# A change to a kernel

A Trainium2 kernel in Tile. Each change is traced through the code before it is run; then its result is given, and at the end why.

## The inputs

From the reference program:

~~~python
D_MODEL = 1024
BATCH = 1
SEQ = 2048
DEPTH = 1
N_MEM = 256
CONV_WIDTH = D_MODEL // 2
CONV_KERNEL = 31
RET_WIDTH = D_MODEL - CONV_WIDTH
RET_HEADS = 4
RET_HEAD_DIM = RET_WIDTH // RET_HEADS
RET_CHUNK = 128
ROPE_BASE = 10000.0
IN_COLS = 2 * CONV_WIDTH + 4 * RET_WIDTH
SPLITS = (CONV_WIDTH, 2 * CONV_WIDTH, 2 * CONV_WIDTH + RET_WIDTH,
          2 * CONV_WIDTH + 2 * RET_WIDTH, 2 * CONV_WIDTH + 3 * RET_WIDTH)
XATTN_HEADS = 4
XATTN_HEAD_DIM = D_MODEL // XATTN_HEADS
D_FF = 4 * D_MODEL
LN_EPS = 1e-5
DN_ALPHA = (2.0 * DEPTH) ** 0.25
DN_BETA = (8.0 * DEPTH) ** -0.25
kernel_name = "deepnorm_conformer_retention_hybrid"
_first_inputs = setup_inputs
_narrow_inputs = setup_inputs
~~~

The reference program's inputs, by name, type and shape:

~~~text
x: float32 [1, 2048, 1024]
mem: float32 [1, 256, 1024]
w_in: float32 [1, 1024, 3072]
conv_w: float32 [1, 31, 512]
conv_b: float32 [1, 512]
conv_ln_g: float32 [1, 512]
conv_ln_b: float32 [1, 512]
ret_gn_g: float32 [1, 512]
ret_gn_b: float32 [1, 512]
w_out: float32 [1, 1024, 1024]
ln1_g: float32 [1, 1024]
ln1_b: float32 [1, 1024]
w_xq: float32 [1, 1024, 1024]
w_xk: float32 [1, 1024, 1024]
w_xv: float32 [1, 1024, 1024]
w_xo: float32 [1, 1024, 1024]
ln2_g: float32 [1, 1024]
ln2_b: float32 [1, 1024]
w_up: float32 [1, 1024, 4096]
w_down: float32 [1, 4096, 1024]
ln3_g: float32 [1, 1024]
ln3_b: float32 [1, 1024]
~~~

## The kernel

This version passes the check below. Parts that the changes do not touch are left out, as marked.

~~~python
import math
from contextlib import ExitStack
import numpy as np
import concourse.bass as bass
import concourse.tile as tile
from concourse import mybir
from concourse.masks import make_identity
from concourse._compat import with_exitstack
F32 = mybir.dt.float32
F32R = mybir.dt.float32r
AF = mybir.ActivationFunctionType
ALU = mybir.AluOpType
PSUM = bass.MemoryType.PSUM
P = 128
D = 1024
S = 2048
KT = D // P
T = 1024
NH = S // T
CW = 512
TAPS = 31
HEADS = 4
HD = 128
NMEM = 256
XH = 4
DFF = 4096
FT = DFF // P
NBLK = FT // 4
EPS = 1e-5
ALPHA = 2.0 ** 0.25
BUFS = {"V": 3, "W": 1, "X": 16, "Ya": 10, "Yb": 6, "Z": 8, "R": 4, "B": 2, "Ha": 2, "Hb": 3, "Hc": 3}
@with_exitstack
def hybrid_layer(ctx: ExitStack, tc: tile.TileContext, a: dict, out: bass.AP):
    nc = tc.nc
    sp = nc.sync
    ordered = {"pe": False, "rest": False}
    def follow(ins, other):
        tc.add_manual_dep(ins.ins, other.ins.name,
                          mybir.DependencyInfo(mybir.DependencyClass.NoSync, mybir.DependencyReason.DATA),
                          reason="order as written")
    class Engine:
        def __init__(self, eng, kind):
            self.eng, self.kind, self.last = eng, kind, None
        def __getattr__(self, name):
            fn = getattr(self.eng, name)
            def op(*args, **kw):
                ins = fn(*args, **kw)
                if ordered[self.kind]:
                    if self.last is not None:
                        follow(ins, self.last)
                    self.last = ins
                return ins
            return op
    pe = Engine(nc.tensor, "pe")
    dve, act, pool = (Engine(e, "rest") for e in (nc.vector, nc.scalar, nc.gpsimd))
    scratch = ctx.enter_context(tc.tile_pool(name="scratch", bufs=1, space=bass.MemoryType.DRAM))
    cu_d = scratch.tile([4, P, S], F32, name="cu_d")
    rt_d = scratch.tile([4, P, S], F32, name="rt_d")
    x1_d = scratch.tile([S, D], F32, name="x1_d")
    x2_d = scratch.tile([S, D], F32, name="x2_d")
    xo_d = [scratch.tile([P, 7, 4, 512], F32, name=f"xo_d{h}") for h in range(NH)]
    h_d = [[scratch.tile([P, 2, 2, 2, 512], F32, name=f"h_d{h}_{b}") for b in range(NBLK)] for h in range(NH)]
    wdo_d = [[scratch.tile([P, 2, 512], F32, name=f"wdo_d{f}_{i}") for i in range(7)] for f in range(FT // 2)]
    const = ctx.enter_context(tc.tile_pool(name="const", bufs=1))
    small = ctx.enter_context(tc.tile_pool(name="small", bufs=4))
    slots = ctx.enter_context(tc.tile_pool(name="slots", bufs=1))
    psum = ctx.enter_context(tc.tile_pool(name="psum", bufs=1, space=PSUM))
    def sb(tag, shape, name, dtype=F32):
        return slots.tile(shape, dtype, name=name, tag=tag, bufs=BUFS[tag])
    def pp(name, cols=512):
        return psum.tile([P, cols], F32, name=name, tag="p", bufs=3)
    def pt_(name):
        return psum.tile([P, 512], F32, name=name, tag="t", bufs=1)
    def psm(name, cols=512):
        return psum.tile([P, cols], F32, name=name, tag="s", bufs=2)
    def pw(name):
        return psum.tile([P, 512], F32, name=name, tag="w", bufs=2)
    last_load = [None]
    def load(dst, src):
        i = sp.dma_start(dst, src)
        if last_load[0] is not None:
            follow(i, last_load[0])
        last_load[0] = i
        return i
    ident = const.tile([P, P], F32, name="ident")
    make_identity(nc, ident)
    eps_t = const.tile([P, 1], F32, name="eps_t")
    pool.memset(eps_t, EPS)
    mhalf = const.tile([P, 4], F32, name="mhalf")
    pool.memset(mhalf, -0.5)
    def matmul(ps, lhsT, rhs, start, stop, **kw):
        pe.matmul(ps, lhsT=lhsT, rhs=rhs, start=start, stop=stop, **kw)
    def transpose(dst, src):
        pe.transpose(dst, src, ident)
    def passes(ps, lhi, llo, rhi, rlo, first, last, **kw):
        matmul(ps, lhi, rhi, first, False, **kw)
        matmul(ps, lhi, rlo, False, False, **kw)
        matmul(ps, llo, rhi, False, last, **kw)
    def run(units, hooks):
        hooks = sorted(hooks, key=lambda q: q[0])
        for i, unit in enumerate(units):
            while hooks and hooks[0][0] <= i:
                hooks.pop(0)[1]()
            unit()
        for _, fn in hooks:
            fn()
    def lo_pool(lo, raw, hi):
        shape = raw.shape
        if len(shape) == 2 and shape[1] > 512:
            for o in range(0, shape[1], 512):
                lo_pool(lo[:, o:o + 512], raw[:, o:o + 512], hi[:, o:o + 512])
        elif len(shape) == 3 and shape[1] * shape[2] > 512:
            for o in range(0, shape[1], shape[1] // 2):
                q = slice(o, o + shape[1] // 2)
                pool.tensor_tensor(lo[:, q, :], raw[:, q, :], hi[:, q, :].bitcast(F32), op=ALU.subtract)
        else:
            pool.tensor_tensor(lo, raw, hi.bitcast(F32), op=ALU.subtract)
    def lo_dve(lo, raw, hi):
        dve.tensor_tensor(lo, raw, hi.bitcast(F32), op=ALU.subtract)
    def half_stats(src, st, i):
        if st is None:
            st = small.tile([P, 2, 6], F32, name="st", tag="st")
        dve.bn_stats(st[:, i, :], src[:, i * 512:(i + 1) * 512])
        return st
    def mean_rstd(src, width, st=None):
        n = width // 512
        if st is None:
            for i in range(n):
                st = half_stats(src, st, i)
        mv = small.tile([P, 2], F32, name="mv", tag="mv")
        dve.bn_aggr(mv, st[:, :n, :])
        rs = small.tile([P, 1], F32, name="rs", tag="rs")
        pool.tensor_tensor(rs, mv[:, 1:2], eps_t, op=ALU.add)
        pool.tensor_tensor(rs, rs, mhalf[:, :1], op=ALU.pow)
        return mv, rs
    def norm(z, st=None):
        norm_late(z, st)()
    def norm_late(z, st=None):
        mv, rs = mean_rstd(z, D, st)
        nb = small.tile([P, 1], F32, name="nb", tag="nb")
        pool.tensor_scalar(nb, mv[:, 0:1], rs, -1.0, op0=ALU.mult, op1=ALU.mult)
        return lambda: act.activation(z, z, AF.Identity, scale=rs, bias=nb)
    def affine(z, g, b, dst, cut=512):
        for eng, sl in ((dve, slice(0, cut)), (pool, slice(cut, 1024)))[:1 if cut == D else 2]:
            eng.tensor_tensor(z[:, sl], z[:, sl], g[:, sl], op=ALU.mult)
            eng.tensor_tensor(z[:, sl], z[:, sl], b[:, sl], op=ALU.add)
        return sp.dma_start(dst, z)
    def layer_norm(z, g, b, dst):
        norm(z)
        return affine(z, g, b, dst)
    def layer_norm_last(z, g, b, dst, st):
        mv, rs = mean_rstd(z, D, st)
        nb = small.tile([P, 1], F32, name="nb", tag="nb")
        pool.tensor_scalar(nb, mv[:, 0:1], rs, -1.0, op0=ALU.mult, op1=ALU.mult)
        sl = slice(704, 1024)
        act.activation(z[:, sl], z[:, sl], AF.Identity, scale=rs, bias=nb)
        pool.tensor_tensor(z[:, sl], z[:, sl], g[:, sl], op=ALU.mult)
        pool.tensor_tensor(z[:, sl], z[:, sl], b[:, sl], op=ALU.add)
        for q in (slice(0, 352), slice(352, 704)):
            dve.scalar_tensor_tensor(z[:, q], z[:, q], mv[:, 0:1], g[:, q], op0=ALU.subtract, op1=ALU.mult)
            dve.scalar_tensor_tensor(z[:, q], z[:, q], rs, b[:, q], op0=ALU.mult, op1=ALU.add)
            sp.dma_start(dst[:, q], z[:, q])
        act.dma_start(dst[:, sl], z[:, sl])
    convw = const.tile([P, 4, TAPS], F32, name="convw")
    convb = const.tile([P, 4], F32, name="convb")
    halo = const.tile([P, 4, TAPS - 1], F32, name="halo")
    mask = const.tile([P, P], F32, name="mask")
    vsc = const.tile([P, HEADS], F32, name="vsc")
    epsn = const.tile([P, HEADS], F32, name="epsn")
    gng = const.tile([P, HEADS], F32, name="gng")
    gnb = const.tile([P, HEADS], F32, name="gnb")
    def load_consts():
        load(convw, a["conv_w"])
        load(convb, a["conv_b"])
        load(mask, a["mask"])
        load(vsc, a["vsc"])
        load(epsn, a["epsn"])
        load(gng, a["ret_gn_g"])
        load(gnb, a["ret_gn_b"])
        dve.tensor_scalar(convw, convw, 0.5, None, op0=ALU.mult)
        dve.tensor_scalar(gng, gng, 0.5, None, op0=ALU.mult)
        dve.tensor_scalar(gnb, gnb, 0.5, None, op0=ALU.mult)
    pending = []
    turn = [0]
    def pump(n):
        for _ in range(n):
            if not pending:
                return
            turn[0] += 1
            q = pending[turn[0] % min(2, len(pending))]
            q.pop(0)()
            if not q:
                pending.remove(q)
    def taps(n, units):
        return [((2 * i + 1) * units // (2 * n), lambda: pump(1)) for i in range(n)]
    def queue_conv(h, c, tb, u):
        state = {}
        o = tb * 512
        def first():
            state["acc"] = pw("cacc")
            dve.tensor_scalar(state["acc"], u[:, o:o + 512], convw[:, c, 0:1], convb[:, c:c + 1],
                              op0=ALU.mult, op1=ALU.add)
        def tap(k):
            dve.scalar_tensor_tensor(state["acc"], u[:, o + k:o + k + 512], convw[:, c, k:k + 1],
                                     state["acc"], op0=ALU.mult, op1=ALU.add)
        def last():
            tap(TAPS - 1)
            ev = sb("Z", [P, 512], "cev")
            act.copy(ev, state["acc"])
            t0 = h * T + o
            sp.dma_start(cu_d[c, :, t0:t0 + 512], ev)
# ... lines 212 to 214 left out
    def raw_ahead(upto):
        while fed[0] < min(upto, len(feed)):
            feed[fed[0]].append(feed[fed[0]][0]())
            fed[0] += 1
    def split_next():
        raw_ahead(fed[1] + 4)
        _, split, raw = feed[fed[1]]
        fed[1] += 1
        split(raw)
    def feed_x(h, tb, k):
        def go():
            raw = sb("R", [P, 2, 512], "xraw")
            t0 = h * T + tb * 512
            load(raw, a["xT"][:, k:k + 2, t0:t0 + 512])
            return raw
        def split(raw):
            hi = sb("X", [P, 2, 512], "xhi", F32R)
            lo = sb("X", [P, 2, 512], "xlo", F32R)
            act.copy(hi, raw)
            (lo_pool if h else lo_dve)(lo, raw, hi)
            xall.setdefault((h, tb), []).append((hi, lo))
        feed.append([go, split])
    def feed_w(i, k):
        def go():
            raw = sb("R", [P, 2, 384], "wraw")
            _, c, part = groups[i]
            load(raw, a["w_in"][c + 4 * part][:, k:k + 2, :])
            return raw
        def split(raw):
            hi = sb("Ya" if k < 6 else "Yb", [P, 2, 384], "whi", F32R)
            lo = sb("Ya" if k < 4 else "Yb", [P, 2, 384], "wlo", F32R)
            act.copy(hi, raw)
            lo_pool(lo, raw, hi)
            wq.setdefault(i, []).append((hi, lo))
        feed.append([go, split])
    def feed_out(k):
        def go():
            raw = sb("R", [P, D], "worw")
            load(raw, a["w_out"][k])
            return raw
        def split(raw):
            hi = sb("X", [P, D], "wohi", F32R)
            lo = sb("X", [P, D], "wolo", F32R)
            act.copy(hi, raw)
            (lo_dve if k < 4 and k % 2 else lo_pool)(lo, raw, hi)
            wout[k] = (hi, lo)
        feed.append([go, split])
    cd = [(1.0 - 2.0 ** (-5 - i)) ** P for i in range(HEADS)]
    states = sb("Z", [P, 2, HEADS, P], "states")
    later = []
    def stages():
        cur = later[:]
        later.clear()
        return cur
    def head_tile(h, hd, tt, wg, sg, gn, extra):
# ... lines 270 to 272 left out
        aux = sb("Hc", [P, 4, P], "aux")
        act.dma_start(aux[:, 0:2, :], a["rope"][gi])
        ps = pp("pjh", 384)
        def unit(k):
            xh, xl = xt[k // 2]
            wh, wl = wg[k // 2]
            passes(ps, xh[:, k % 2, tk], xl[:, k % 2, tk], wh[:, k % 2, :], wl[:, k % 2, :], k == 0, k == KT - 1)
        run([lambda k=k: unit(k) for k in range(KT)], stages() + extra + taps(2 if (h, hd) == (NH - 1, 3) and tt > 3 else 4 if tt else 2, 8))
        qk4 = ps[:, 0:256].rearrange("p (g s d) -> p g s d", g=2, s=2)
        rab = sb("Ha", [P, 512], "rab")
        def v4(t):
            return t.rearrange("p (g s d) -> p g s d", g=2, s=2)
        def tab(i):
            return aux[:, i, :].rearrange("p (s d) -> p s d", s=2).unsqueeze(1).broadcast_to([P, 2, 2, 64])
# ... lines 287 to 290 left out
        qkb = sb("Hb", [P, 512], "qkb")
# ... lines 292 to 296 left out
        if j == 0:
            gn["yr"] = sb("B", [P, 2, 512], "yr")
            gn["bst"] = small.tile([P, 4, 6], F32, name="bst", tag="bst")
            gn["mv"] = small.tile([P, 4, 2], F32, name="mv4", tag="mv4")
        yr, bst, mv4 = gn["yr"], gn["bst"], gn["mv"]
        ysb = yr[:, 0, :]
        def s1():
            pt = pt_("pt")
            transpose(pt[:, 0:P], qk[:, 0:P])
            transpose(pt[:, P:2 * P], qk[:, P:2 * P])
            act.copy(qkT, pt[:, 0:256])
            psW = psm("psW", P)
            matmul(psW, qk[:, P:2 * P], vt, True, True)
            if gi == 0:
                act.copy(new, psW)
            else:
                dve.scalar_tensor_tensor(new, old, cd[hd], psW, op0=ALU.mult, op1=ALU.add)
        def s2():
            psS = psm("psS", P)
            matmul(psS, qkT[:, P:2 * P], qkT[:, 0:P], True, True)
            dve.scalar_tensor_tensor(sT, psS, 1.0 / cd[hd], mask, op0=ALU.mult, op1=ALU.mult)
            later.append((2, s3))
        def s3():
# ... lines 320 to 328 left out
            rs4 = small.tile([P, 4], F32, name="rs4", tag="rs4")
# ... lines 330 to 332 left out
            later.append((1, s4))
        def s4():
            rs4 = gn["rs"]
            for i in range(4):
                y = ysb[:, i * P:(i + 1) * P]
                dve.tensor_scalar(y, y, mv4[:, i, 0:1], rs4[:, i:i + 1], op0=ALU.subtract, op1=ALU.mult)
            later.append((6, s5))
        def s5():
            pyt = pt_("pyt")
            for i in range(4):
                transpose(pyt[:, i * P:(i + 1) * P], ysb[:, i * P:(i + 1) * P])
            r = yr[:, 1, :]
            act.activation(r, pyt, AF.Identity, scale=gng[:, hd:hd + 1], bias=gnb[:, hd:hd + 1])
            tb = tt // 4
            pool.tensor_tensor(r, r, sg[:, tb * 512:(tb + 1) * 512], op=ALU.mult)
            t0 = h * T + tb * 512
            sp.dma_start(rt_d[hd, :, t0:t0 + 512], r)
        later.append((4, s1))
        later.append((8, s2))
    NT = S // P
    wout = {}
    def bcast(tag, names, width):
        t = sb(tag, [P, len(names), width], "bc_" + names[0])
        for i, n in enumerate(names):
            load(t[:, i, :], a[n].partition_broadcast(P))
        return [t[:, i, :] for i in range(len(names))]
    order = [4, 5, 6, 7, 0, 1, 2, 3]
    blk = {}
    ready = {}
    clgb = []
    def load_b(tt):
        if tt % 2 == 0:
            t0 = tt * P
            for nm, src in (("c", cu_d), ("r", rt_d)):
                blk[nm, tt] = blk[nm, tt + 1] = sb("Ya", [P, 4, 256], nm + "blk")
                load(blk[nm, tt], src[:, :, t0:t0 + 256].rearrange("c p t -> p c t"))
        xr = sb("Z", [P, D], "xr")
        load(xr, a["x"][tt * P:(tt + 1) * P, :])
        ready[tt] = [xr]
    def prep_b(tt, bank):
        cblk = blk.pop(("c", tt))
        tk = slice((tt % 2) * P, (tt % 2 + 1) * P)
        pt = bank("bt")
        for c in range(4):
            transpose(pt[:, c * P:(c + 1) * P], cblk[:, c, tk])
        ready[tt] += [pt, *mean_rstd(pt, CW)]
# ... lines 379 to 383 left out
        hhi = sb("Yb", [P, KT, P], "hhi", F32R)
        hlo = sb("Yb", [P, KT, P], "hlo", F32R)
        z = sb("Ha", [P, CW], "z")
        dve.scalar_tensor_tensor(z, pt, mv[:, 0:1], clg, op0=ALU.subtract, op1=ALU.mult)
        dve.scalar_tensor_tensor(z, z, rs, clb, op0=ALU.mult, op1=ALU.add)
        th = sb("Hb", [P, CW], "thb")
        act.activation(th, z, AF.Tanh, scale=0.5)
        act.copy(hhi[:, 4:8, :], rblk[:, :, tk])
        lo_pool(hlo[:, 4:8, :], rblk[:, :, tk], hhi[:, 4:8, :])
        def silu():
            dve.scalar_tensor_tensor(z, th, 1.0, z, op0=ALU.add, op1=ALU.mult)
        ready[tt] = [xr, hhi, hlo, z, silu]
    def prep_b2(tt):
        xr, hhi, hlo, z, _ = ready[tt]
        pb = psm("bt2")
        for c in range(4):
            transpose(pb[:, c * P:(c + 1) * P], z[:, c * P:(c + 1) * P])
        h2 = hhi[:, 0:4, :].rearrange("p c t -> p (c t)")
        l2 = hlo[:, 0:4, :].rearrange("p c t -> p (c t)")
        act.mul(h2, pb, 0.5)
        dve.scalar_tensor_tensor(l2, pb, 0.5, h2.bitcast(F32), op0=ALU.mult, op1=ALU.subtract)
    def out_b(tt, hooks):
        xr, hhi, hlo = ready.pop(tt)[:3]
        ps = [pp("po") for _ in range(2)]
        def unit(n, i):
            sl = slice(n * 512, (n + 1) * 512)
            k = order[i]
            whi, wlo = wout[k]
            passes(ps[n], hhi[:, k, :], hlo[:, k, :], whi[:, sl], wlo[:, sl], i == 0, i == KT - 1)
            if i == KT - 1:
                dve.scalar_tensor_tensor(xr[:, sl], xr[:, sl], ALPHA, ps[n], op0=ALU.mult, op1=ALU.add)
# ... lines 415 to 420 left out
    def load_cln():
        clgb.extend(bcast("Ya", ["conv_ln_g", "conv_ln_b"], CW))
        load_b(0)
    def tail_hooks(tt):
        hooks = {1: [(1, load_cln)], 5: [(1, lambda: prep_b(0, pp)), (7, lambda: prep_b1(0))],
                 6: [(3, lambda: ready[0][4]()), (5, lambda: load_b(1))], 7: [(1, lambda: prep_b2(0))]}
        return hooks.get(tt, [])
    mem = []
    def load_mem():
        for k in range(0, KT, 4):
            raw = sb("R", [P, 4, NMEM], "mraw")
            load(raw, a["memT"][:, k:k + 4, :])
            hi = sb("Ya", [P, 4, NMEM], "mhi", F32R)
            lo = sb("Ya", [P, 4, NMEM], "mlo", F32R)
            act.copy(hi, raw)
            lo_pool(lo, raw, hi)
            mem.append((hi, lo))
    def load_c(w, i, dve_lo, tag="Yb"):
        raw = sb("R", [P, D], "craw")
        load(raw, a[w][i])
        hi = sb(tag, [P, D], "chi", F32R)
        lo = sb(tag, [P, D], "clo", F32R)
        act.copy(hi, raw)
        (lo_dve if dve_lo else lo_pool)(lo, raw, hi)
        return hi, lo
    KP = range(0, KT, 2)
# ... lines 447 to 459 left out
    for _ in range(2 * len(KP)):
# ... lines 461 to 466 left out
            u = sb("Z", [P, TAPS - 1 + T], "u")
# ... lines 468 to 471 left out
            sg = sb("Z", [P, T], "sg")
            for tb in range(2):
                ps = [pp("pj") for _ in range(3)]
                th = sb("Z", [P, 2, 512], "th")
                o = TAPS - 1 + tb * 512
                def proj(j, k):
                    wh, wl = wg[k // 2]
                    xh, xl = xall[h, tb][k // 2]
                    w = slice(j * P, (j + 1) * P)
                    passes(ps[j], wh[:, k % 2, w], wl[:, k % 2, w], xh[:, k % 2, :], xl[:, k % 2, :],
                           k == 0, k == KT - 1)
# ... lines 483 to 486 left out
                def gate_u():
                    act.activation(th[:, 0, :], ps[1], AF.Tanh, scale=0.5)
                    dve.scalar_tensor_tensor(u[:, o:o + 512], th[:, 0, :], 1.0, ps[0], op0=ALU.add, op1=ALU.mult)
# ... lines 490 to 510 left out
    for tt in range(NT):
# ... lines 512 to 547 left out
                tl.append((sb("Z", [P, 4, NMEM], "thi", F32R), sb("Z", [P, 4, NMEM], "tlo", F32R)))
# ... lines 549 to 563 left out
                qk_t[fp, n] = (sb("X", [P, 2, 512], "qkh", F32R), sb("X", [P, 2, 512], "qkl", F32R))
# ... lines 565 to 576 left out
    def vo_tile(name):
        i = 2 * len(vo) + (name == "vol")
        return sb("Ya" if i < 10 else "Yb", [P, D], name, F32R)
# ... lines 580 to 583 left out
            raw = sb("R", [P, D], "oraw")
# ... lines 585 to 612 left out
    def d_load(tt):
        xr = sb("Z", [P, D], "xd")
        load(xr, x1_d[tt * P:(tt + 1) * P, :])
        stage[tt] = xr
    def d_in(tt, g):
        if g == 0:
            hi = sb("R", [P, KT, P], "dhi", F32R)
            lo = sb("R", [P, KT, P], "dlo", F32R)
# ... lines 621 to 626 left out
        hs = hi[:, g * 4:(g + 1) * 4, :].rearrange("p c t -> p (c t)")
        act.copy(hs, pt)
        lo_dve(lo[:, g * 4:(g + 1) * 4, :].rearrange("p c t -> p (c t)"), pt, hs)
    def d_score(tt, n, ps, hooks):
        xr, hi, lo = stage[tt]
        def unit(k):
            qh, ql = qk_t[k // 2, n]
            passes(ps, hi[:, k, :], lo[:, k, :], qh[:, k % 2, :], ql[:, k % 2, :], k == 0, k == KT - 1)
        run([lambda k=k: unit(k) for k in range(KT)], hooks)
# ... lines 636 to 651 left out
    def d_probs(tt, g):
        pr, parts = probs[tt]
        pt = (psm if g else pt_)("dp")
        for c in range(4):
            o = (g * 4 + c) * P
            transpose(pt[:, c * P:(c + 1) * P], pr[:, o:o + P])
        ta, tb_ = ph[tt % 2][g]
        hi = sb(ta, [P, 512], "phi", F32R)
        lo = sb(tb_, [P, 512], "plo", F32R)
        act.copy(hi, pt)
        lo_dve(lo, pt, hi)
        parts.append((hi, lo))
    def d_out(tt, hooks=()):
        xr = stage.pop(tt)[0]
        parts = probs.pop(tt)[1]
        ps = [pp("po") for _ in range(2)]
        def unit(n, k):
            sl = slice(n * 512, (n + 1) * 512)
            hi, lo = parts[k // 4]
            c = slice((k % 4) * P, (k % 4 + 1) * P)
            passes(ps[n], hi[:, c], lo[:, c], vo[k][0][:, sl], vo[k][1][:, sl], k == 0, k == KT - 1)
            if k == KT - 1:
                dve.scalar_tensor_tensor(xr[:, sl], xr[:, sl], ALPHA, ps[n], op0=ALU.mult, op1=ALU.add)
# ... lines 675 to 679 left out
    def x2_turn(tt, g):
        xr = normed[tt]
        pt = (pt_ if g else psm)("xt")
        for c in range(4):
            o = (g * 4 + c) * P
            transpose(pt[:, c * P:(c + 1) * P], xr[:, o:o + P])
        if g:
            normed.pop(tt)
        h, j = tt // 8, tt % 8 // 2
        half = [slice(0, 512), slice(512, 1024)]
        def keep(i, t):
            sp.dma_start(xo_d[h][:, i - 1, :, j * P:(j + 1) * P], t.rearrange("p (k t) -> p k t", k=4))
        if g == 0:
            pair[tt % 2] = sb("V" if tt < NT - 2 else "Ya", [P, D], "xv")
        x0 = pair[0]
        if tt % 2 == 0:
            act.copy(x0[:, half[g]], pt)
            keep((1, 2)[g], x0[:, half[g]])
            return
        x1 = pair[1]
        if g == 0:
            ts = pair[2] = sb("V" if tt < NT - 2 else "Yb", [P, D], "xs")
            act.copy(x1[:, half[0]], pt)
            dve.tensor_tensor(ts[:, half[0]], pt, x0[:, half[0]], op=ALU.subtract)
            keep(5, ts[:, half[0]])
        else:
            ts = pair[2]
            act.copy(x1[:, half[1]], pt)
            keep(3, x1[:, half[1]])
            dve.tensor_tensor(ts[:, half[1]], pt, ts[:, half[0]], op=ALU.subtract)
            dve.tensor_tensor(x1[:, half[0]], pt, x1[:, half[0]], op=ALU.subtract)
            keep(6, ts[:, half[1]])
            keep(7, x1[:, half[0]])
            pool.tensor_tensor(x0[:, half[1]], x0[:, half[1]], ts[:, half[1]], op=ALU.subtract)
            keep(4, x0[:, half[1]])
    first_load = [True]
    def eload(dst, src):
        i = load(dst, src)
        if first_load[0]:
            follow(i, stores[NT - 4])
            first_load[0] = False
        return i
    TURN = [1, 2, 6, 7, 5, 3, 4]
    DTURN = [1, 2, 6, 7, 5, 4, 3]
    XTAG = {1: "X", 2: "X", 6: "X", 7: "X", 5: "Ya", 3: "Ya", 4: "Yb"}
    xo = {}
    def x_operand(h, i):
        parts = []
        for k in (0, 2):
            raw = sb("R", [P, 2, 512], "er")
            eload(raw, xo_d[h][:, i - 1, k:k + 2, :])
            hi = sb(XTAG[i], [P, 2, 512], "ehi", F32R)
            lo = sb(XTAG[i], [P, 2, 512], "elo", F32R)
            act.copy(hi, raw)
            lo_dve(lo, raw, hi)
            parts.append((hi, lo))
        xo[h, i] = parts
    def split(z, src, lo):
        act.copy(z[:, 0, :], src)
        lo(z[:, 1, :], src, z[:, 0, :])
    def left_sums(a11, a12, a21, a22, s1, s2, s4, eng):
        eng.tensor_tensor(s1, a21, a22, op=ALU.add)
        eng.tensor_tensor(s2, s1, a11, op=ALU.subtract)
        eng.tensor_tensor(a21, a11, a21, op=ALU.subtract)
        eng.tensor_tensor(s4, a12, s2, op=ALU.subtract)
        return {1: a11, 2: a12, 3: s4, 4: a22, 5: s1, 6: s2, 7: a21}
    wup = {}
    def up_weights(f):
        a0, a1 = sb("R", [P, D], "ur0"), sb("R", [P, D], "ur1")
        eload(a0, a["w_up"][2 * f])
        eload(a1, a["w_up"][2 * f + 1])
        sa, sc = sb("V", [P, D], "us"), sb("W", [P, 512], "us4")
        c0, c1 = slice(0, 512), slice(512, 1024)
        ops = left_sums(a0[:, c0], a0[:, c1], a1[:, c0], a1[:, c1], sa[:, c0], sa[:, c1], sc, pool)
        for i in TURN:
            z = sb("Z", [P, 2, 512], "uo", F32R)
            split(z, ops[i], lo_pool if i == 4 else lo_dve)
            wup[f, i] = z
    def down_weights(f):
        b0, b1 = sb("R", [P, D], "dr0"), sb("R", [P, D], "dr1")
        eload(b0, a["w_down"][2 * f])
        eload(b1, a["w_down"][2 * f + 1])
        c0, c1 = slice(0, 512), slice(512, 1024)
        sa, t4 = sb("V", [P, D], "ds"), sb("W", [P, 512], "ds4")
        pool.tensor_tensor(sa[:, c0], b0[:, c1], b0[:, c0], op=ALU.subtract)
        pool.tensor_tensor(sa[:, c1], b1[:, c1], sa[:, c0], op=ALU.subtract)
        pool.tensor_tensor(b0[:, c1], b1[:, c1], b0[:, c1], op=ALU.subtract)
        pool.tensor_tensor(t4, b1[:, c0], sa[:, c1], op=ALU.subtract)
        ops = {1: b0[:, c0], 2: b1[:, c0], 3: b1[:, c1], 4: t4, 5: sa[:, c0], 6: sa[:, c1], 7: b0[:, c1]}
        for n, i in enumerate(DTURN):
            z = sb(("Ya", "Yb")[n % 2], [P, 2, 512], "dw", F32R)
            split(z, ops[i], lo_dve)
            sp.dma_start(wdo_d[f][i - 1], z.bitcast(F32))
    class Chain:
        pass
    def up_product(ps, c, i, start):
        w = wup.pop((c.f, i))
        x = xo[c.h, i]
        for k in range(4):
            hi, lo = x[k // 2]
            sl = slice(k * P, (k + 1) * P)
            passes(ps, w[:, 0, sl], w[:, 1, sl], hi[:, k % 2, :], lo[:, k % 2, :], start and k == 0, k == 3,
                   skip_group_check=True)
    def h_tile(c, f, tb):
        return sb("Hc" if f == tb else "Ha", [P, 512], "hs"), h_d[c.h][c.f // 2][:, c.f % 2, f, tb, :]
    def squared(c, f, tb, ps, snap):
        t, dst = h_tile(c, f, tb)
        if snap is None:
            act.activation(t, ps, AF.Relu)
            dve.scalar_tensor_tensor(t, ps, 0.0, t, op0=ALU.max, op1=ALU.mult)
        else:
            dve.tensor_tensor(t, ps, snap, op=ALU.add)
            act.activation(t, t, AF.Relu)
            act.activation(t, t, AF.Square)
        sp.dma_start(dst, t)
    def snapshot(ps):
        t = sb("Hb", [P, 512], "sn")
        act.copy(t, ps)
        return t
    def up_rest3(c):
        up_product(c.a, c, 3, False)
        squared(c, 0, 1, c.a, None)
    def up_rest4(c):
        up_product(c.c, c, 4, False)
        squared(c, 1, 0, c.c, c.s2)
    DOWN_AT = [[2, 4, 6, 8, 10, 12, 14], [1, 3, 4, 6, 8, 9, 11, 13, 14]]
    def up_phase(h, extra, nxt):
        last = None
        final = FT // 2 - 1
        for f in range(FT // 2):
            c = Chain()
            c.h, c.f = h, f
            if f < final or h + 1 < NH:
                up_weights((f + 1) % (final + 1))
            if f in DOWN_AT[h]:
                down_weights(7 * h + DOWN_AT[h].index(f))
            end = nxt if f == final else lambda i: None
            c.a = pp("ua")
            up_product(c.a, c, 1, True)
            end(1)
            s1 = snapshot(c.a)
            for fn in extra.get(f, ()):
                fn()
            b = pw("ub")
            up_product(b, c, 2, True)
            end(2)
            squared(c, 0, 0, b, s1)
            if last:
                up_rest3(last)
            up_product(c.a, c, 6, False)
            end(6)
            c.s2 = snapshot(c.a)
            if last:
                up_rest4(last)
            c.c = psm("uc")
            up_product(c.c, c, 7, True)
            end(7)
            up_product(c.a, c, 5, False)
            s3 = snapshot(c.a)
            squared(c, 1, 1, c.c, s3)
            end(5)
            last = c
        up_rest3(last)
        nxt(3)
        up_rest4(last)
        nxt(4)
    wdn = {}
    wn = [0]
    def down_operands(blk, turn):
        for i in turn:
            for f in (2 * blk, 2 * blk + 1):
                z = sb("X" if wn[0] % 22 < 16 else "Yb", [P, 2, 512], "do", F32R)
                wn[0] += 1
                eload(z.bitcast(F32), wdo_d[f][i - 1])
                wdn[f, i] = z
    def hidden(h, blk, g, first=False):
        raw = {}
        for n, (f, tb) in enumerate(((0, 0), (0, 1), (1, 1), (1, 0))):
            raw[f, tb] = sb("R" if first else ("Hb", "Hb", "Hb", "Ha")[n], [P, 2, 256], "hr")
            eload(raw[f, tb], h_d[h][blk][:, :, f, tb, g * 256:(g + 1) * 256])
        s1, s2, s4 = (sb("V" if first else "Hc", [P, 2, 256], n) for n in ("hs1", "hs2", "hs4"))
        ops = left_sums(raw[0, 0], raw[1, 0], raw[0, 1], raw[1, 1], s1, s2, s4, dve)
        out = {}
        for i in DTURN:
            z = sb("Ya", [P, 2, 2, 256], "ho", F32R)
            act.copy(z[:, 0], ops[i])
            (lo_dve if i in (2, 4) else lo_pool)(z[:, 1], ops[i], z[:, 0])
            out[i] = z
        return out
    acc = {}
    fresh = set()
    def load_acc(h, g):
        for tt in range(4 * g, 4 * g + 4):
            z = sb("Z" if h == 0 or tt == 7 else "R" if tt < 4 else "V", [P, D], "acc")
            eload(z, x2_d[h * T + tt * P:h * T + (tt + 1) * P, :])
            acc[h, tt] = z
            fresh.update({(h, tt, 0), (h, tt, 1)})
    def add_to(h, tt, n, ps):
        z = acc[h, tt][:, n * 512:(n + 1) * 512]
        if (h, tt, n) in fresh:
            fresh.discard((h, tt, n))
            dve.scalar_tensor_tensor(z, z, ALPHA, ps, op0=ALU.mult, op1=ALU.add)
        else:
            dve.tensor_tensor(z, z, ps, op=ALU.add)
    def down_group(h, blk, g, hop, qs, done):
        def product(ps, i, q, start):
            cols = slice(q * P, (q + 1) * P)
            z = hop[i]
            for n in range(2):
                w = wdn[2 * blk + n, i]
                passes(ps, z[:, 0, n, cols], z[:, 1, n, cols], w[:, 0, :], w[:, 1, :], start and n == 0, n == 1,
                       skip_group_check=True)
        banks = {}
        for i in DTURN:
            for q in qs:
                t0 = 4 * g + 2 * q
                if i == 1:
                    banks["a", q] = pp("da")
                elif i == 2:
                    banks["b", q] = pw("db")
                elif i == 7:
                    banks["c", q] = psm("dc")
                ps = banks["b" if i == 2 else "c" if i in (7, 4) else "a", q]
                product(ps, i, q, i in (1, 2, 7))
                tt, n = {1: (t0, 0), 2: (t0, 0), 6: (t0 + 1, 0), 7: (t0 + 1, 1), 5: (t0 + 1, 1), 4: (t0 + 1, 0),
                         3: (t0, 1)}[i]
                add_to(h, tt, n, ps)
                if done and i in (3, 4):
                    done(tt)
    def done(h, tt):
        z = acc[h, tt]
        t0 = h * T + tt * P
        if h == NH - 1 and tt == 6:
            layer_norm_last(z, l3g, l3b, out[t0:t0 + P, :], half_stats(z, half_stats(z, None, 0), 1))
        else:
            layer_norm(z, l3g, l3b, out[t0:t0 + P, :])
    steps = [(h, blk, g) for h in range(NH) for blk in range(NBLK) for g in range(2)]
    hops = {}
    def down_all():
        waiting = []
        for k, (h, blk, g) in enumerate(steps):
            if blk == 0:
                load_acc(h, g)
            if k + 1 < len(steps):
                hops[k + 1] = hidden(*steps[k + 1])
            if blk + 1 < NBLK:
                down_operands(blk + 1, DTURN[4:] if g else DTURN[:4])
            elif h + 1 < NH:
                down_operands(0, DTURN[4:] if g else DTURN[:4])
            hop = hops.pop(k)
            if blk < NBLK - 1:
                down_group(h, blk, g, hop, (0, 1), None)
                if waiting:
                    done(*waiting.pop(0))
            elif h < NH - 1:
                down_group(h, blk, g, hop, (0, 1), lambda tt: waiting.append((h, tt)))
            else:
                for q in range(2):
                    down_group(h, blk, g, hop, (q,), lambda tt: done(h, tt))
    for tt in range(3):
        d_load(tt)
    for tt in range(2):
        for g in range(2):
            d_in(tt, g)
    l2g, l2b = [bcast("B", [n], D)[0] for n in ("ln2_g", "ln2_b")]
    stores = {}
    ordered["pe"] = True
    for tt in range(NT + 1):
        ph0 = [(3, lambda: d_probs(tt - 1, 0)), (5, lambda: d_probs(tt - 1, 1))] if tt else []
        out_hooks = []
        if tt < NT:
            pr = sb("Z", [P, D], "pr")
            sm = small.tile([P, XH], F32, name="sm", tag="sm")
            mx = small.tile([P, XH], F32, name="mx", tag="mx")
            ps = pw("psc")
            d_score(tt, 0, ps, ph0)
            d_soft(tt, 0, ps, pr, mx, sm)
            ps = pw("psc")
            hooks = []
            if tt + 3 < NT:
                d_load(tt + 3)
            if tt + 2 < NT:
                hooks = [(3, lambda: d_in(tt + 2, 0)), (5, lambda: d_in(tt + 2, 1))]
            d_score(tt, 1, ps, hooks)
            d_soft(tt, 1, ps, pr, mx, sm)
            probs[tt] = (pr, [])
            if tt == NT - 1:
                up_weights(0)
                for i in TURN[:4]:
                    x_operand(0, i)
                out_hooks = [(11, lambda: d_probs(tt, 0)), (13, lambda: d_probs(tt, 1))]
        if 2 <= tt < NT:
            out_hooks += [(4, lambda: x2_turn(tt - 2, 0)), (7, lambda: x2_turn(tt - 2, 1))]
        if tt >= 1:
            stores[tt - 1] = d_out(tt - 1, out_hooks)
    for i in TURN[4:]:
        x_operand(0, i)
    up_phase(0, {0: [lambda: x2_turn(NT - 2, 0), lambda: x2_turn(NT - 2, 1)],
                 1: [lambda: x2_turn(NT - 1, 0), lambda: x2_turn(NT - 1, 1)]}, lambda i: x_operand(1, i))
    l3g, l3b = [bcast("B", [n], D)[0] for n in ("ln3_g", "ln3_b")]
    def first_down(i):
        if i in DTURN[:5]:
            down_operands(0, [i])
        if i == 4:
            down_operands(0, DTURN[5:])
        if i == 5:
            hops[0] = hidden(*steps[0], first=True)
    up_phase(1, {}, first_down)
    down_all()
def _constants():
    f32 = np.float32
    half = HD // 2
    inv = np.power(f32(10000.0), -np.linspace(0.0, 1.0, half, dtype=f32)).astype(f32)
    ang = (np.arange(S, dtype=f32)[:, None] * inv[None, :]).astype(f32)
    c, s = np.cos(ang).astype(f32), np.sin(ang).astype(f32)
    rope = np.stack([np.concatenate([c, c], 1), np.concatenate([-s, s], 1)], 1)
    rope = np.ascontiguousarray(rope.reshape(S // P, P, 2, HD))
    i = np.arange(P, dtype=np.float64)
    mask = (i[None, :] >= i[:, None]).astype(f32)
    lg = np.log1p(-2.0 ** (-5.0 - np.arange(HEADS, dtype=np.float64)))
    vsc = np.exp(-lg[None, :] * (i[:, None] + 1.0)).astype(f32)
    cn = np.exp(lg[None, :] * (i[:, None] + 1.0 + P)) * HD ** -0.5
    epsn = (EPS / (cn * cn)).astype(f32)
    return {"rope": rope, "mask": mask, "vsc": vsc, "epsn": epsn}
_ORDER = ["x", "xT", "memT", "w_in", "conv_w", "conv_b", "conv_ln_g", "conv_ln_b", "ret_gn_g", "ret_gn_b",
          "w_out", "ln1_g", "ln1_b", "w_xq", "w_xk", "w_xv", "w_xo", "ln2_g", "ln2_b", "w_up", "w_down",
          "ln3_g", "ln3_b", "rope", "mask", "vsc", "epsn"]
def kernel(**inputs):
    import concourse.bacc as _bacc
    from concourse.bass_utils import run_bass_kernel_spmd as _run
    v = {n: np.asarray(t) for n, t in inputs.items()}
    def tiles(w, cols):
        return w.reshape(KT, P, -1, cols).transpose(2, 1, 0, 3)
    w_in = v["w_in"][0].reshape(KT, P, 6, 4, P)
    groups = [w_in[:, :, [0, 1, 5], c] for c in range(4)] + [w_in[:, :, [2, 3, 4], c] for c in range(4)]
# ... lines 1015 to 1036 left out
    for n in _ORDER:
        arr = np.ascontiguousarray(lay[n])
        arrays[f"in_{n}_dram"] = arr
        aps[n] = nc.dram_tensor(f"in_{n}_dram", arr.shape, mybir.dt.from_np(arr.dtype), kind="ExternalInput").ap()
    out = nc.dram_tensor("out_0_dram", (S, D), F32, kind="ExternalOutput").ap()
# ... lines 1042 to 1046 left out
~~~

## The check

Each version is built for the chip and then run in the instruction-level simulator with its race detector on. The run must end, and the outputs must be finite and agree with the reference within bounds. A version can fail by a data race, a semaphore race, a deadlock, NaN or inf, wrong values, a read of memory that it has not written, or a refusal by the build. The simulator fills memory that was never written with NaN and refuses most reads of bytes that still belong to an earlier tile. Tile gives a tile its slot at its first write; tiles of one tag take their slots in the order in which the code first writes them, while other ready work may be reordered; a deadlock over slots is found when the kernel is built.

## Change 1, to the kernel above

~~~diff
--- before.py
+++ after.py
@@ -25,7 +25,8 @@
 XH = 4
 DFF = 4096
 FT = DFF // P
-NBLK = FT // 4
+NF = FT // 2
+DEEP = 4
 EPS = 1e-5
 ALPHA = 2.0 ** 0.25
 BUFS = {"V": 3, "W": 1, "X": 16, "Ya": 10, "Yb": 6, "Z": 8, "R": 4, "B": 2, "Ha": 2, "Hb": 3, "Hc": 3}
@@ -59,7 +60,7 @@
     x1_d = scratch.tile([S, D], F32, name="x1_d")
     x2_d = scratch.tile([S, D], F32, name="x2_d")
     xo_d = [scratch.tile([P, 7, 4, 512], F32, name=f"xo_d{h}") for h in range(NH)]
-    h_d = [[scratch.tile([P, 2, 2, 2, 512], F32, name=f"h_d{h}_{b}") for b in range(NBLK)] for h in range(NH)]
+    h_d = [scratch.tile([P, 4, 2, 2, NF, P], F32, name=f"h_d{h}") for h in range(NH)]
     wdo_d = [[scratch.tile([P, 2, 512], F32, name=f"wdo_d{f}_{i}") for i in range(7)] for f in range(FT // 2)]
     const = ctx.enter_context(tc.tile_pool(name="const", bufs=1))
     small = ctx.enter_context(tc.tile_pool(name="small", bufs=4))
@@ -720,7 +721,6 @@
             first_load[0] = False
         return i
     TURN = [1, 2, 6, 7, 5, 3, 4]
-    DTURN = [1, 2, 6, 7, 5, 4, 3]
     XTAG = {1: "X", 2: "X", 6: "X", 7: "X", 5: "Ya", 3: "Ya", 4: "Yb"}
     xo = {}
     def x_operand(h, i):
@@ -766,7 +766,7 @@
         pool.tensor_tensor(b0[:, c1], b1[:, c1], b0[:, c1], op=ALU.subtract)
         pool.tensor_tensor(t4, b1[:, c0], sa[:, c1], op=ALU.subtract)
         ops = {1: b0[:, c0], 2: b1[:, c0], 3: b1[:, c1], 4: t4, 5: sa[:, c0], 6: sa[:, c1], 7: b0[:, c1]}
-        for n, i in enumerate(DTURN):
+        for n, i in enumerate(TURN):
             z = sb(("Ya", "Yb")[n % 2], [P, 2, 512], "dw", F32R)
             split(z, ops[i], lo_dve)
             sp.dma_start(wdo_d[f][i - 1], z.bitcast(F32))
@@ -781,14 +781,15 @@
             passes(ps, w[:, 0, sl], w[:, 1, sl], hi[:, k % 2, :], lo[:, k % 2, :], start and k == 0, k == 3,
                    skip_group_check=True)
     def h_tile(c, f, tb):
-        return sb("Hc" if f == tb else "Ha", [P, 512], "hs"), h_d[c.h][c.f // 2][:, c.f % 2, f, tb, :]
+        return sb("Hc" if f == tb else "Ha", [P, 4, P], "hs"), h_d[c.h][:, :, f, tb, c.f, :]
     def squared(c, f, tb, ps, snap):
         t, dst = h_tile(c, f, tb)
+        ps = ps.rearrange("p (q t) -> p q t", q=4)
         if snap is None:
             act.activation(t, ps, AF.Relu)
             dve.scalar_tensor_tensor(t, ps, 0.0, t, op0=ALU.max, op1=ALU.mult)
         else:
-            dve.tensor_tensor(t, ps, snap, op=ALU.add)
+            dve.tensor_tensor(t, ps, snap.rearrange("p (q t) -> p q t", q=4), op=ALU.add)
             act.activation(t, t, AF.Relu)
             act.activation(t, t, AF.Square)
         sp.dma_start(dst, t)
@@ -844,98 +845,154 @@
         up_rest4(last)
         nxt(4)
     wdn = {}
-    wn = [0]
-    def down_operands(blk, turn):
-        for i in turn:
-            for f in (2 * blk, 2 * blk + 1):
-                z = sb("X" if wn[0] % 22 < 16 else "Yb", [P, 2, 512], "do", F32R)
-                wn[0] += 1
-                eload(z.bitcast(F32), wdo_d[f][i - 1])
-                wdn[f, i] = z
-    def hidden(h, blk, g, first=False):
+    DOWN = 2 * NF
+    def w_load(f, i):
+        tag = "X" if i in (1, 2, 6, 7) else "Ya" if i in (5, 3) or f % 4 < 2 else "V"
+        z = sb(tag, [P, 2, 512], "do", F32R)
+        eload(z.bitcast(F32), wdo_d[f % NF][i - 1])
+        wdn[f, i] = z
+    hraw = {}
+    hops = {}
+    hn = [0]
+    def h_load(k, tags):
+        h, q = k // NF, k % 4
         raw = {}
+        f0 = k % NF
+        m = min(DEEP, NF - f0)
         for n, (f, tb) in enumerate(((0, 0), (0, 1), (1, 1), (1, 0))):
-            raw[f, tb] = sb("R" if first else ("Hb", "Hb", "Hb", "Ha")[n], [P, 2, 256], "hr")
-            eload(raw[f, tb], h_d[h][blk][:, :, f, tb, g * 256:(g + 1) * 256])
-        s1, s2, s4 = (sb("V" if first else "Hc", [P, 2, 256], n) for n in ("hs1", "hs2", "hs4"))
-        ops = left_sums(raw[0, 0], raw[1, 0], raw[0, 1], raw[1, 1], s1, s2, s4, dve)
-        out = {}
-        for i in DTURN:
-            z = sb("Ya", [P, 2, 2, 256], "ho", F32R)
-            act.copy(z[:, 0], ops[i])
-            (lo_dve if i in (2, 4) else lo_pool)(z[:, 1], ops[i], z[:, 0])
-            out[i] = z
-        return out
+            raw[f, tb] = sb(tags[n], [P, DEEP, P], "hr")
+            eload(raw[f, tb][:, :m, :], h_d[h][:, q, f, tb, f0:f0 + m, :])
+            if m < DEEP:
+                eload(raw[f, tb][:, m:, :], h_d[h][:, q, f, tb, :DEEP - m, :])
+        hraw[k] = raw, [sb(t, [P, DEEP, P], "hs") for t in tags[4:]]
+    def h_sum(k, n):
+        raw, (s1, s2, s4) = hraw[k]
+        if n == 0:
+            dve.tensor_tensor(s1, raw[0, 1], raw[1, 1], op=ALU.add)
+        elif n == 1:
+            dve.tensor_tensor(s2, s1, raw[0, 0], op=ALU.subtract)
+        elif n == 2:
+            dve.tensor_tensor(raw[0, 1], raw[0, 0], raw[0, 1], op=ALU.subtract)
+        else:
+            dve.tensor_tensor(s4, raw[1, 0], s2, op=ALU.subtract)
+    def h_split(k, i):
+        raw, (s1, s2, s4) = hraw[k]
+        src = {1: raw[0, 0], 2: raw[1, 0], 3: s4, 4: raw[1, 1], 5: s1, 6: s2, 7: raw[0, 1]}[i]
+        z = sb("R" if hn[0] % 10 < 4 else "Yb", [P, 2, DEEP, P], "ho", F32R)
+        hn[0] += 1
+        act.copy(z[:, 0], src)
+        (lo_dve if i in (6, 7, 3) else lo_pool)(z[:, 1], src, z[:, 0])
+        hops[k, i] = z
     acc = {}
-    fresh = set()
-    def load_acc(h, g):
-        for tt in range(4 * g, 4 * g + 4):
-            z = sb("Z" if h == 0 or tt == 7 else "R" if tt < 4 else "V", [P, D], "acc")
+    def load_acc(h, q):
+        for tt in (2 * q, 2 * q + 1):
+            z = sb("Z", [P, D], "acc")
             eload(z, x2_d[h * T + tt * P:h * T + (tt + 1) * P, :])
             acc[h, tt] = z
-            fresh.update({(h, tt, 0), (h, tt, 1)})
-    def add_to(h, tt, n, ps):
-        z = acc[h, tt][:, n * 512:(n + 1) * 512]
-        if (h, tt, n) in fresh:
-            fresh.discard((h, tt, n))
+    def down_product(c, ps, i, start):
+        z = hops.pop((c.k, i))
+        for j in range(DEEP):
+            w = wdn[c.k + j, i]
+            passes(ps, z[:, 0, j, :], z[:, 1, j, :], w[:, 0, :], w[:, 1, :], start and j == 0, j == DEEP - 1,
+                   skip_group_check=True)
+        wdn.pop((c.k, i))
+    fresh = {}
+    def add_to(c, row, n, ps):
+        key = c.k // NF, 2 * (c.k % 4) + row
+        z = acc[key][:, n * 512:(n + 1) * 512]
+        if (key, n) in fresh:
+            dve.tensor_tensor(z, z, ps, op=ALU.add)
+        else:
+            fresh[key, n] = True
             dve.scalar_tensor_tensor(z, z, ALPHA, ps, op0=ALU.mult, op1=ALU.add)
-        else:
-            dve.tensor_tensor(z, z, ps, op=ALU.add)
-    def down_group(h, blk, g, hop, qs, done):
-        def product(ps, i, q, start):
-            cols = slice(q * P, (q + 1) * P)
-            z = hop[i]
-            for n in range(2):
-                w = wdn[2 * blk + n, i]
-                passes(ps, z[:, 0, n, cols], z[:, 1, n, cols], w[:, 0, :], w[:, 1, :], start and n == 0, n == 1,
-                       skip_group_check=True)
-        banks = {}
-        for i in DTURN:
-            for q in qs:
-                t0 = 4 * g + 2 * q
-                if i == 1:
-                    banks["a", q] = pp("da")
-                elif i == 2:
-                    banks["b", q] = pw("db")
-                elif i == 7:
-                    banks["c", q] = psm("dc")
-                ps = banks["b" if i == 2 else "c" if i in (7, 4) else "a", q]
-                product(ps, i, q, i in (1, 2, 7))
-                tt, n = {1: (t0, 0), 2: (t0, 0), 6: (t0 + 1, 0), 7: (t0 + 1, 1), 5: (t0 + 1, 1), 4: (t0 + 1, 0),
-                         3: (t0, 1)}[i]
-                add_to(h, tt, n, ps)
-                if done and i in (3, 4):
-                    done(tt)
-    def done(h, tt):
-        z = acc[h, tt]
-        t0 = h * T + tt * P
-        if h == NH - 1 and tt == 6:
-            layer_norm_last(z, l3g, l3b, out[t0:t0 + P, :], half_stats(z, half_stats(z, None, 0), 1))
-        else:
-            layer_norm(z, l3g, l3b, out[t0:t0 + P, :])
-    steps = [(h, blk, g) for h in range(NH) for blk in range(NBLK) for g in range(2)]
-    hops = {}
+    class Norm:
+        def __init__(self, h, tt):
+            self.z = acc[h, tt]
+            self.dst = out[h * T + tt * P:h * T + (tt + 1) * P, :]
+        def stats(self):
+            self.late = norm_late(self.z)
+        def scale(self):
+            self.late()
+        def finish(self):
+            affine(self.z, l3g, l3b, self.dst)
+    NORMS = {13: [(0, 0, 3)], 14: [(0, 1, 0), (0, 2, 3)], 15: [(0, 3, 0)], 16: [(0, 4, 0), (0, 5, 3)],
+             17: [(0, 6, 0)], 18: [(0, 7, 0)],
+             29: [(1, 0, 3)], 30: [(1, 1, 0), (1, 2, 3)], 31: [(1, 3, 0), (1, 4, 3), (1, 5, 4)]}
     def down_all():
-        waiting = []
-        for k, (h, blk, g) in enumerate(steps):
-            if blk == 0:
-                load_acc(h, g)
-            if k + 1 < len(steps):
-                hops[k + 1] = hidden(*steps[k + 1])
-            if blk + 1 < NBLK:
-                down_operands(blk + 1, DTURN[4:] if g else DTURN[:4])
-            elif h + 1 < NH:
-                down_operands(0, DTURN[4:] if g else DTURN[:4])
-            hop = hops.pop(k)
-            if blk < NBLK - 1:
-                down_group(h, blk, g, hop, (0, 1), None)
-                if waiting:
-                    done(*waiting.pop(0))
-            elif h < NH - 1:
-                down_group(h, blk, g, hop, (0, 1), lambda tt: waiting.append((h, tt)))
-            else:
-                for q in range(2):
-                    down_group(h, blk, g, hop, (q,), lambda tt: done(h, tt))
+        last = None
+        carry = []
+        for k in range(DOWN):
+            c = Chain()
+            c.k = k
+            nx = k + 1 if k + 1 < DOWN else None
+            todo = {u: [] for u in range(8)}
+            for u, fn in carry:
+                todo[u].append(fn)
+            carry = []
+            for h, tt, u in NORMS.get(k, ()):
+                o = Norm(h, tt)
+                for j, fn in enumerate((o.stats, o.scale, o.finish)):
+                    if u + j < 7:
+                        todo[u + j].append(fn)
+                    else:
+                        carry.append((u + j - 7, fn))
+            if nx is not None:
+                todo[1].append(lambda: (h_sum(nx, 0), h_split(nx, 1)))
+                todo[2].append(lambda: (h_sum(nx, 1), h_split(nx, 2)))
+                todo[4].append(lambda: (h_sum(nx, 2), h_split(nx, 6), h_split(nx, 7), h_sum(nx, 3)))
+                todo[5].append(lambda: (h_split(nx, 5), h_split(nx, 3)))
+                todo[6].append(lambda: h_split(nx, 4))
+            def after(u, i):
+                f = k + DEEP if i not in (3, 4) else k + DEEP - 1
+                if f < DOWN + DEEP - 1 and (i not in (3, 4) or k):
+                    w_load(f, i)
+                if u == 5 and k + 2 < DOWN:
+                    h_load(k + 2, ["Hb", "Hb", "Hb", "Ha", "Hc", "Hc", "Hc"])
+                if u == 2 and k + 1 < DOWN and (k + 1) % NF < 4:
+                    load_acc((k + 1) // NF, (k + 1) % 4)
+                for fn in todo[u]:
+                    fn()
+            c.a = pp("da")
+            down_product(c, c.a, 1, True)
+            add_to(c, 0, 0, c.a)
+            after(0, 1)
+            b = pw("db")
+            down_product(c, b, 2, True)
+            add_to(c, 0, 0, b)
+            after(1, 2)
+            if last:
+                down_product(last, last.a, 3, False)
+                add_to(last, 0, 1, last.a)
+            after(2, 3)
+            down_product(c, c.a, 6, False)
+            add_to(c, 1, 0, c.a)
+            after(3, 6)
+            if last:
+                down_product(last, last.c, 4, False)
+                add_to(last, 1, 0, last.c)
+            after(4, 4)
+            c.c = psm("dc")
+            down_product(c, c.c, 7, True)
+            add_to(c, 1, 1, c.c)
+            after(5, 7)
+            down_product(c, c.a, 5, False)
+            add_to(c, 1, 1, c.a)
+            after(6, 5)
+            last = c
+        for _, fn in carry:
+            fn()
+        down_product(last, last.c, 4, False)
+        add_to(last, 1, 0, last.c)
+        o = Norm(1, 7)
+        o.stats()
+        z = acc[1, 6]
+        st = half_stats(z, None, 0)
+        o.scale()
+        o.finish()
+        down_product(last, last.a, 3, False)
+        add_to(last, 0, 1, last.a)
+        t0 = T + 6 * P
+        layer_norm_last(z, l3g, l3b, out[t0:t0 + P, :], half_stats(z, st, 1))
     for tt in range(3):
         d_load(tt)
     for tt in range(2):
@@ -978,13 +1035,19 @@
                  1: [lambda: x2_turn(NT - 1, 0), lambda: x2_turn(NT - 1, 1)]}, lambda i: x_operand(1, i))
     l3g, l3b = [bcast("B", [n], D)[0] for n in ("ln3_g", "ln3_b")]
     def first_down(i):
-        if i in DTURN[:5]:
-            down_operands(0, [i])
-        if i == 4:
-            down_operands(0, DTURN[5:])
+        for f in range(DEEP):
+            w_load(f, i)
+        if i == 2:
+            h_load(0, ["Z"] * 7)
+            h_load(1, ["Hb", "Hb", "Hb", "Ha", "Hc", "Hc", "Hc"])
         if i == 5:
-            hops[0] = hidden(*steps[0], first=True)
+            ordered["rest"] = True
     up_phase(1, {}, first_down)
+    for n in range(4):
+        h_sum(0, n)
+    for i in TURN:
+        h_split(0, i)
+    load_acc(0, 0)
     down_all()
 def _constants():
     f32 = np.float32
~~~

### Trace

1. Hunks in order.
 - Constants: NBLK goes, NF = 16 and DEEP = 4 arrive. BUFS is unchanged.
 - `h_d` becomes one DRAM tile per half, [P, 4, 2, 2, 16, P].
 - DTURN goes. `down_weights` walks TURN with tags Ya/Yb alternating.
 - `h_tile`/`squared`: tile [P, 4, P], strided DRAM destination, rearranged PSUM and snapshot views.
 - Down phase: `w_load` (X, Ya, V), `h_load` (four raw and three sum tiles, tags passed in), `h_sum`, `h_split` (R, Yb), `load_acc` (Z), `down_product`, `add_to`, `Norm`, and a 32-step `down_all` on banks p, w, s.
 - `first_down`: weights at every i, `h_load(0)` and `h_load(1)` at i == 2, ordering of the other engines at i == 5. After `up_phase(1)`: sums and splits of step 0, `load_acc(0, 0)`.

2. `h_d` indices. The writer is `h_d[c.h][:, :, f, tb, c.f, :]`, shape [P, 4, P], matching tile [P, 4, P]. The reader is `h_d[h][:, q, f, tb, f0:f0 + m, :]`, shape [P, m, P]. k = 0: f0 = 0, m = 4. k = 13: f0 = 13, m = 3, then `:DEEP - m` reads index 0. k = 15: m = 1, then indices 0..2. All are in bounds. Quarter q holds columns q*128..; tb is the parity of the token tile (`pair[tt % 2]`, `j = tt % 8 // 2`), so q, tb is tile 2q + tb. `add_to` uses `2 * (c.k % 4) + row`, which agrees.

3. Coverage of the hidden blocks. Quarter q in half 0 runs at k = q, q+4, q+8, q+12, with windows of four. For q = 1: 1-4, 5-8, 9-12, 13-15 plus 0. All 16 appear once. The weights use `wdo_d[f % NF]`, and wdn[16, i] holds block 0, the same block as the wrapped hidden column. Consistent.

4. Algebra. Bank a holds P1, P1+P6, P1+P6+P5, and then +P3; bank c holds P7, then P7+P4. Additions: (0,0) gets P1 and P2; (1,0) gets P1+P6 and P7+P4; (1,1) gets P7 and P1+P6+P5; (0,1) gets the last a. These are the removed table's sums. `h_sum` 0..3 match `left_sums` under a11 = raw[0,0], a12 = raw[1,0], a21 = raw[0,1], a22 = raw[1,1]. Splits 1 and 2 take raw[0,0] and raw[1,0], unmodified; split 7 follows sum 2, which overwrites raw[0,1], and sum 0 read raw[0,1] earlier. Right.

5. PSUM. At step k, `last.a` and `c.a` take two of the three p banks, b one w bank; `last.c` ends before `c.c`. `start` is true on the first matmul of products 1, 2 and 7, each in its own bank, so no other open group loses its written bits.

6. Weight slots. X: four i values by four live blocks = 16. Ya: eight for i = 5, 3 and two for i = 4 = 10. V: two of 3. At k = 0, `after(0, 1)` loads f = 4 once wdn[0, 1] has had its last reader. For i = 3, 4 at k = 1, f = 4 follows the last product of block 0. At k = 31, f = 34 < 35 is loaded for 3 and 4, and the tail reads 31..34. Complete. Initial X loads: `w_load(0..3, 1)` needs four slots, which x operand 1 (two parts, hi and lo) vacates after its last product. Fine.

7. Z at i == 2. The final f = 15 has seven `uo` tiles in Z, and products 1 and 2 have used two. With 8 slots, three are free, and `h_load(0, ["Z"] * 7)` writes four raw tiles. Does the fourth stall for ever? It takes the slot of wup(15, 6) after product 6, which needs c.a, the bank already holding product 1, and no later load. It clears. The three sum tiles are written only after `up_phase`.

8. Hb at i == 2. `h_load(1, ["Hb", "Hb", "Hb", "Ha", "Hc", "Hc", "Hc"])` runs inside `end(2)`, in the middle of f = 15. The code order of first writes under Hb is then: s1 of f = 15 (`s1 = snapshot(c.a)`), raw[0,0], raw[0,1], raw[1,1] of step 1, then `c.s2 = snapshot(c.a)` after product 6, then `s3 = snapshot(c.a)` after product 5. `snapshot` takes `sb("Hb", [P, 512], "sn")`, and Hb has 3 slots.

9. Can the three raws all get slots? s1 is released after `squared(c, 0, 0, b, s1)`, whose adder needs b. Older snapshots are released by `up_rest4(last)`, which follows product 6 and does not need Hb. So the raws take all three slots. Then s2 has to wait until one raw tile of step 1 is released.

10. Who reads those raws? Only `h_sum(1, n)` and `h_split(1, i)`, called through `todo` in `down_all` at k = 0. raw[1,1] is read by sum 0 and split 4; raw[0,0] by sums 1 and 2 as well as split 1; raw[0,1] by sum 0, then sum 2 and split 7. Every one of the three needs `dve.tensor_tensor(s1, raw[0, 1], raw[1, 1], op=ALU.add)` or a sum after it before its release.

11. Could that sum run ahead, since DVE is not ordered before i == 5? Its output s1 is an Hc tile, first written in `down_all`. Under Hc the tile of `squared(c, 1, 1, c.c, s3)` for f = 15 is written earlier in the code, and first writes of one tag keep code order. That tile's first write is `dve.tensor_tensor(t, ps, snap..., op=ALU.add)` with snap = s3. So sum 0 waits for s3.

12. s3 is the second Hb tile after the raws and follows s2 in tag order; besides, product 5 writes c.a, which s2 must have read. So s2 waits for a raw's release, the release waits for sum 0, sum 0 waits for the (1,1) squared tile, that waits for s3, and s3 waits for s2. The cycle closes. `ordered["rest"] = True`, set in `end(5)` after s3, adds a further edge in the same direction: the `down_all` sums are chained behind `up_rest3` and `up_rest4`.

13. Is there an escape? The snapshot tag is fixed, Hb has no fourth slot, and a raw with a reader outstanding keeps its slot. The removed code took `"R" if first` for the raws and V for the sums at this point, and in `first_down` called `hidden` only at i == 5, after s3; both protections are gone with this hunk. Left-out bodies (d_in, d_out and others) precede this phase and cannot release these tiles.

14. Remaining places. h_split slots: step 0 takes R four times and Yb three; step 1 starts Yb, Yb, Yb, then R as products free them. Norm uses `small` tags st, mv, rs, nb with 4 slots. The acc tile of (0, 0) in Z is written after the step-0 raws are read. Nothing found there would be met earlier than the cycle.

15. Weighing: the arithmetic, indices and banks hold up. The Hb cycle does not depend on timing, because it rests on slot count and code order of first writes. It should be met when the kernel is built, as a deadlock over slots, before any value is computed.

Verdict before the run: it deadlocks (chance of passing: 4 in 100).

### Result

The version deadlocked.

~~~text
DeadlockException: Deadlock detected!
Tile hr_17154 (needed by I-17155, InstDMACopy from kernel.py::81) is waiting for a slot of tag 'Hb' of pool 'slots' (bufs=3); all of that tag's slots are held by hr_17150, hr_17152, sn_17044.
If the tiles on a line above must be live at the same time, raise bufs= for their tag or give some of them another tag.
  line 1105, in kernel: with tile.TileContext(nc) as tc:
~~~

## Trying a fix

Tile hr_17154, third Hb raw of `h_load(1, ...)`, waits while hr_17150 and hr_17152, the first two, and sn_17044 hold Hb. Counting ids back from 17150 makes sn_17044 f = 14's `c.s2`, not an f = 15 snapshot. Its reader is `up_rest4(last)`, later in f = 15, whose result is an Ha tile. `h_load(1, ...)` at i == 2 puts raw[1,0] ahead of that tile under Ha, and `load` chains raw[1,0] behind hr_17154: a cycle. Step 9 overlooked Ha; the cycle of steps 10 to 12 would come next. The repair must start these loads after the last up-phase use of Ha, Hb and Hc. Moving them to i == 5 fails likewise: f = 15's `c.s2` still awaits its Ha tile. `nxt(4)` follows the final `up_rest4`.

~~~diff
--- before.py
+++ after.py
@@ -1040,4 +1040,5 @@
         if i == 2:
             h_load(0, ["Z"] * 7)
+        if i == 4:
             h_load(1, ["Hb", "Hb", "Hb", "Ha", "Hc", "Hc", "Hc"])
         if i == 5:
~~~

At i == 4 every snapshot and squared tile precedes the step-1 raws under its tag, so Hb and Ha drain without them. `h_load(0, ...)` stays: its four Z raws need one free slot plus those released by f = 14's products 3 and 4 and f = 15's product 6. Splits reuse their ten R and Yb slots ten tiles apart, after consumption. The remaining risk is a second fault in the down phase or the final norms, hidden until now. Chance of passing: 88 in 100.

The patched version passed the check.

The run confirms that loading step 1 at i == 4 clears the slot deadlock and that the rest of the change passes with it; it was not run on a chip. The id count behind `sn_17044`, the failure claimed for i == 5 and the cycle said to come next are readings of the code, not runs. The patch cures the fault and gives up only the earlier start of these loads within f = 15. The "must" in the try holds only while the step-1 raws keep the tags Hb and Ha: raws under other tags with free slots would not meet this cycle. Nor does Hc belong in it, since the Hc tiles of step 1 are first written in `down_all` wherever `h_load(1, ...)` is called.

## Why change 1 failed

The deciding rules are the stated one, that tiles of one tag are first written in code order, and the load chain, from `follow(i, last_load[0])` in the code. Together they let a raw hold back a tile of another tag. Before the change, `"R" if first` kept the first raws out of Hb and Ha, and in `first_down` `hidden` was called only at i == 5.

On a chip. The build stops while the instructions are being ordered, so no program exists and nothing reaches a chip.

The trace in hindsight. The forecast of a deadlock was right, but the message shows other holders of Hb than the cycle traced needs. Step 8 found the right call, tag and moment. Step 9 is false: "So the raws take all three slots." Only two do, because the third waits for `up_rest4(last)` to read f = 14's `c.s2`, and that read writes an Ha tile that comes after raw[1,0] under Ha. Step 12's loop starts from a state that the build never reached. Step 7 miscounts: "three are free" leaves out the Z tiles of f = 14's products 3 and 4, which run after `end(2)`; one is free, and the other three come from f = 14's product 3, f = 15's product 6 and f = 14's product 4, in that order, none of which needs a later load. The patched version keeps `h_load(0, ["Z"] * 7)` at i == 2 and the indices, banks and weight slots of steps 2 to 6, and passes the check with them.

To carry over. When a prefetch takes slots of a tag whose earlier tiles are still held, follow each held slot to its last reader and check every tag that reader writes, with the load chain as an edge, since tiles of one tag are first written in code order.
